# A change to a kernel

A Trainium2 kernel in Tile for eight cores. Each change is traced through the code before it is run; then its result is given, and at the end why.

## The inputs

From the reference program:

~~~python
D_MODEL = 1024
BATCH = 1
SEQ = 512
DEPTH = 2
N_A = DEPTH // 2
N_B = DEPTH - N_A
HG_HEADS = 8
HG_EXPAND = 128
HG_FDIM = HG_HEADS * HG_EXPAND
HG_HEAD_V = D_MODEL // HG_HEADS
HG_CHUNK = 64
DA_HEADS = 8
DA_HEAD_DIM = D_MODEL // (2 * DA_HEADS)
DA_V_DIM = 2 * DA_HEAD_DIM
DA_QDIM = DA_HEADS * 2 * DA_HEAD_DIM
DA_VDIM_TOTAL = DA_HEADS * DA_V_DIM
Q_BLOCK = 128
REL_BUCKETS = 32
REL_MAX_DIST = 128
D_FF = 2816
CONV_W = 3
EPS = 1e-6
kernel_name = 'yoco_hgrn2_diffattn_convffn'
_drawn_inputs = setup_float32
def setup_float32(seed: int = 0) -> dict:
    key = jax.random.key(0)
    ks = jax.random.split(key, 22)
    def nrm(k, shape, scale):
        return jax.random.normal(k, shape, jnp.float32) * scale
    def gain(k, shape):
        return 1.0 + nrm(k, shape, 0.02)
    D = D_MODEL
    return {
        'x': nrm(ks[0], (BATCH, SEQ, D), 1.0),
        'a_w_in': nrm(ks[1], (N_A, D, 3 * HG_FDIM + HG_HEADS * HG_HEAD_V), D ** -0.5),
        'a_w_out': nrm(ks[2], (N_A, HG_HEADS * HG_HEAD_V, D), (HG_HEADS * HG_HEAD_V) ** -0.5),
        'a_gnorm': gain(ks[3], (N_A, HG_HEADS * HG_HEAD_V)),
        'a_lb_logits': nrm(ks[4], (N_A + 1, HG_FDIM), 0.5),
        'b_w_q': nrm(ks[5], (N_B, D, DA_QDIM), D ** -0.5),
        'b_w_o': nrm(ks[6], (N_B, DA_VDIM_TOTAL, D), DA_VDIM_TOTAL ** -0.5),
        'b_lam_q1': nrm(ks[7], (N_B, DA_HEAD_DIM), 0.1),
        'b_lam_k1': nrm(ks[8], (N_B, DA_HEAD_DIM), 0.1),
        'b_lam_q2': nrm(ks[9], (N_B, DA_HEAD_DIM), 0.1),
        'b_lam_k2': nrm(ks[10], (N_B, DA_HEAD_DIM), 0.1),
        'b_subln': gain(ks[11], (N_B, DA_V_DIM)),
        'kv_norm': gain(ks[12], (D,)),
        'kv_w': nrm(ks[13], (D, DA_QDIM + DA_VDIM_TOTAL), D ** -0.5),
        'rel_table': nrm(ks[14], (REL_BUCKETS, DA_HEADS), 0.5),
        'norm_mix': gain(ks[15], (DEPTH, D)),
        'norm_ffn': gain(ks[16], (DEPTH, D)),
        'ffn_w_up': nrm(ks[17], (DEPTH, D, 2 * D_FF), D ** -0.5),
        'ffn_conv_w': nrm(ks[18], (DEPTH, CONV_W, 2 * D_FF), CONV_W ** -0.5),
        'ffn_conv_b': nrm(ks[19], (DEPTH, 2 * D_FF), 0.02),
        'ffn_w_down': nrm(ks[20], (DEPTH, D_FF, D), D_FF ** -0.5),
        'final_norm': gain(ks[21], (D,)),
    }
def setup_float32(seed=0):
    import zlib
    import numpy as np
    out = dict(_drawn_inputs(seed))
    spreads = {}
    factors = {'a_gnorm': 4.178,
     'b_lam_k1': 24.272,
     'b_lam_q2': 21.912,
     'b_lam_k2': 33.955,
     'b_subln': 24.53,
     'kv_norm': 4.083,
     'norm_ffn': 2.907,
     'final_norm': 7.537,
     'b_lam_q1': 8.0,
     'ffn_conv_b': 2.777}
    for name, (base, spread) in spreads.items():
        noise = np.random.default_rng([zlib.crc32(name.encode()), seed]).standard_normal(out[name].shape)
        drawn = base * np.exp(spread * noise) if base else spread * noise
        out[name] = __import__('jax').numpy.asarray(drawn.astype(out[name].dtype))
    for name, factor in factors.items():
        out[name] = (out[name] * factor).astype(out[name].dtype)
    return out
def setup_inputs():
    return {k: jnp.asarray(v).astype(jnp.bfloat16) for k, v in setup_float32(0).items()}
~~~

## The kernel

This version passes the check below. Parts that the changes do not touch are left out, as marked.

~~~python
import math
import numpy as np
import ml_dtypes
from concourse import mybir
import concourse.bass as bass
BF = mybir.dt.bfloat16
F32 = mybir.dt.float32
HF = mybir.dt.float16
U8 = mybir.dt.uint8
ALU = mybir.AluOpType
AF = mybir.ActivationFunctionType
AX = mybir.AxisListType
EPS = 1e-6
GROUPS = [list(range(8))]
LAMBDA_INIT = 0.8 - 0.6 * math.exp(-0.3 * 1)
NEG = -1e30
MS = (128, 128, 96)
R8 = ("core_a", "core_b", "hbm")
def input_shard_spec():
    return {
        "a_gnorm": (None, R8),
        "a_lb_logits": (None, R8),
        "norm_ffn": (None, R8),
        "a_w_out": (None, None, R8),
        "b_w_q": (None, None, R8),
        "b_w_o": (None, None, R8),
        "ffn_w_down": (None, R8, None),
        "rel_table": (None, R8),
    }
def _bucket(n):
    n = max(n, 0)
    if n < 16:
        return n
    v = np.log(np.float32(max(n, 1)) / np.float32(16)) / np.float32(math.log(128 / 16))
    return min(16 + int(np.float32(v) * np.float32(16)), 31)
def _consts():
    eye = np.eye(128, dtype=np.float32)
    anti = eye[::-1].copy()
    s = np.arange(128)
    mask = ((s[:, None] <= s[None, :]) & (s[:, None] // 64 == s[None, :] // 64)).astype(np.uint8)
    onehot = np.zeros((33, 640), np.float32)
    for m in range(640):
        rel = 511 - m
        onehot[_bucket(rel) if rel >= 0 else 32, m] = 1.0
    fold = np.zeros((128, 68), np.float32)
    for p in range(128):
        fold[p, 3 + 4 * (p % 16)] = 1.0
    place = np.zeros((128, 1920), np.float32)
    place[:, 896:1024] = eye
    m4 = (s[:64, None] // 4 == s[None, :64] // 4).astype(np.float32)
    b = lambda a: a.astype(ml_dtypes.bfloat16)
    return dict(eye=b(eye), anti=b(anti), mask=mask, onehot=b(onehot), fold=b(fold), place=b(place), m4=m4)
def kernel(tc, ins, outs):
    nc = tc.nc
    V, A, P, T, SP = nc.vector, nc.scalar, nc.gpsimd, nc.tensor, nc.sync
    C = {k: nc.inline_tensor(v, name="kc_" + k) for k, v in _consts().items()}
    rk = nc.sync.partition_id()
    rkp = nc.gpsimd.partition_id()
    ds = bass.ds
    out_flat = outs[0][0].flatten()
    with (
        tc.sbuf_pool(name="w", bufs=1) as wp,
        tc.sbuf_pool(name="a", bufs=1) as ap_,
        tc.sbuf_pool(name="t", bufs=2) as tp,
        tc.tile_pool(name="dr", bufs=1, space=bass.MemoryType.DRAM) as dr,
        tc.tile_pool(name="psm", bufs=4, space=bass.MemoryType.PSUM) as psm,
        tc.tile_pool(name="pss", bufs=4, space=bass.MemoryType.PSUM) as pss,
    ):
        def mm():
            return psm.tile([128, 512], F32, name="mm", tag="mm")
        def sm():
            return pss.tile([128, 512], F32, name="sm", tag="sm")
        def smb():
            return pss.tile([128, 1024], BF, name="smb", tag="sm")
        xsb = wp.tile([128, 4, 1024], BF, name="xsb", tag="e0")
        xv = ins["x"][0].rearrange("(n p) d -> p n d", p=128)
        ident = wp.tile([128, 128], BF, name="ident")
        stg = wp.tile([24, 128], BF, name="stg")
        stb = wp.tile([6, 128], BF, name="stb")
        stc = wp.tile([16, 352], BF, name="stc")
        win = wp.tile([128, 4, 8, 128], BF, name="win", tag="e2")
        wiv = ins["a_w_in"][0].rearrange("(k p) (s f) -> p s k f", p=128, s=4)
        anti = wp.tile([128, 128], BF, name="anti")
        onehot = wp.tile([33, 640], BF, name="onehot")
        tab = wp.tile([33, 1], BF, name="tab")
        V.memset(tab[:], NEG)
        mask = wp.tile([128, 128], U8, name="mask")
        ones = wp.tile([128, 128], BF, name="ones")
        onesf = wp.tile([128, 256], F32, name="onesf")
        negh = wp.tile([128, 4], F32, name="negh")
        xc = wp.tile([128, 4, 128], BF, name="xc")
        cw = ins["ffn_conv_w"][:, :, :].rearrange("l t (g c) -> (l t g) c", g=2)
        cb = ins["ffn_conv_b"][:, :].rearrange("l (g c) -> (l g) c", g=2)
        lamv = wp.tile([128, 4, 64], BF, name="lamv")
        kvw = ins["kv_w"][:, :].rearrange("d (s c) -> s d c", s=2)
        def wtile(name, tag=None):
            return wp.tile([128, 8, 128], BF, name=name, tag=tag or name)
        def colw(t, src):
            SP.dma_start(out=t[:], in_=src.rearrange("(k p) c -> p k c", p=128))
        wout, wk, wq, wv, wo = wtile("wout", "e3"), wtile("wk"), wtile("wq"), wtile("wv"), wtile("wo")
        wup = [wp.tile([128, 2, 8, 352], BF, name=f"wup{l}") for l in range(2)]
        wdn = [wp.tile([128, 3, 1024], BF, name="wdn0"), None]
        def load_up(l):
            uv = ins["ffn_w_up"][l].rearrange("(k p) (g c) -> p g k c", p=128, g=2)
            for g in range(2):
                SP.dma_start(out=wup[l][:, g], in_=uv[:, g, :, ds(rk * 352, 352)])
        def load_dn(l):
            for j, m in enumerate(MS):
                SP.dma_start(out=wdn[l][0:m, j], in_=ins["ffn_w_down"][l][j * 128 : j * 128 + m, :])
        def load_in(s_):
            SP.dma_start(out=win[:, s_], in_=wiv[:, s_, :, ds(rk * 128, 128)])
        A.dma_start(out=stg[0:16, :], in_=ins["norm_mix"][:, :].rearrange("l (k p) -> (l k) p", p=128))
        A.dma_start(out=stg[16:24, :], in_=ins["kv_norm"][:].rearrange("(k p) -> k p", p=128))
        A.dma_start(out=stb[1:3, :], in_=ins["a_lb_logits"][:, :])
        A.dma_start(out=stb[0:1, :], in_=ins["a_gnorm"][:, :])
        P.dma_start(out=stc[0:12, :], in_=cw[:, ds(rkp * 352, 352)])
        P.dma_start(out=stc[12:16, :], in_=cb[:, ds(rkp * 352, 352)])
        P.dma_start(out=stb[3:4, :], in_=ins["b_subln"][:, :])
        P.dma_start(out=stb[4:6, :], in_=ins["norm_ffn"][:, :])
        identh = wp.tile([128, 128], HF, name="identh")
        epsc = wp.tile([128, 1], F32, name="epsc")
        P.memset(epsc[:], EPS)
        econ = wp.tile([128, 2], F32, name="econ")
        P.memset(econ[:], math.e)
        P.memset(negh[:], -0.5)
        P.memset(ones[:], 1.0)
        P.memset(onesf[:], 1.0)
        SP.dma_start(out=ident[:], in_=C["eye"][:, :])
        with tc.manual_schedule(engines={mybir.EngineType.SP}):
            for n in range(2):
                SP.dma_start(out=xsb[:, n, :], in_=xv[:, n, :])
            load_in(1)
            for n in range(2, 4):
                SP.dma_start(out=xsb[:, n, :], in_=xv[:, n, :])
            load_in(0)
            load_in(2)
            SP.dma_start(out=mask[:], in_=C["mask"][:, :])
            load_in(3)
            SP.dma_start(out=xc[:], in_=xv[:, :, ds(rk * 128, 128)])
            colw(wout, ins["a_w_out"][0])
            load_up(0)
            load_dn(0)
            SP.dma_start(out=onehot[:], in_=C["onehot"][:, :])
            SP.dma_start(out=tab[0:32, :], in_=ins["rel_table"][:, :])
            SP.dma_start(out=anti[:], in_=C["anti"][:, :])
            for i, nm in enumerate(("b_lam_q1", "b_lam_k1", "b_lam_q2", "b_lam_k2")):
                SP.dma_start(out=lamv[:, i, :], in_=ins[nm][0:1, :].to_broadcast([128, 64]))
            colw(wk, kvw[0][:, ds(rk * 128, 128)])
            colw(wq, ins["b_w_q"][0])
            colw(wv, kvw[1][:, ds(rk * 128, 128)])
        fold = wp.tile([128, 68], BF, name="fold")
        m4 = wp.tile([64, 64], F32, name="m4")
        fgain = wp.tile([64, 256], BF, name="fgain")
        fg_src = ins["final_norm"][:].rearrange("(g c) -> g c", g=4)
        fg4 = wp.tile([4, 256], BF, name="fg4")
        sel4 = wp.tile([4, 64], BF, name="sel4")
        csel = nc.inline_tensor(
            (np.arange(4)[:, None] == (np.arange(64)[None, :] % 4)).astype(ml_dtypes.bfloat16), name="kc_sel4"
        )
        H2 = range(2)
        big = [[ap_.tile([128, 8, 256], HF, name=f"rx_{i}{h}") for h in H2] for i in range(5)]
        r_o, r_x1, r_y0, r_x2, r_o2 = big
        r_x3, r_f = r_x1, [r_y0[0], r_x2[0], r_y0[1], r_x2[1]]
        r_y1 = [t[:].rearrange("p (n g) c -> p n (g c)", n=2) for t in r_o]
        s_o, s_x1, s_x2, s_x3 = [[ap_.tile([128, 8, 2], F32, name=f"sx_{i}{h}") for h in H2] for i in range(4)]
        shared = [t for lst in (*big, s_o, s_x1, s_x2, s_x3) for t in lst]
        with tc.collective(replica_groups=GROUPS, shared_outs=[t[:] for t in shared], sems=28) as cc:
            free_sems = list(cc.sems)
            def xchg(dst, src, **pat):
                s = free_sems.pop(0)
                inc = cc.remote_dma_broadcast_einops(dst, src, remote_sem=s, **pat)
                cc.wait_inc(s, inc, acquire=[dst])
            def gather(dst, src):
                xchg(dst[:], src, repeat="R p f -> S p R f")
            def power(ss, n, dt=F32):
                r = tp.tile([128, n], dt, name=f"rs_r{n}", tag=f"rs_r{n}{dt}", bufs=4)
                P.tensor_tensor(r[:], ss, negh[:, 0:n], op=ALU.pow)
                return r
            def mean(ss, dim, n):
                t = tp.tile([128, n], F32, name=f"rs_t{n}", tag=f"rs_t{n}", bufs=3)
                V.tensor_scalar(t[:], ss, 1.0 / dim, EPS, op0=ALU.mult, op1=ALU.add)
                return t
            def bcast(r, n, name):
                ps = sm()
                for i in range(n):
                    T.matmul(ps[:, i * 128 : (i + 1) * 128], lhsT=r[:, i : i + 1].to_broadcast([128, 128]), rhs=ident[:], start=True, stop=True)
                rb = tp.tile([128, n * 128], F32, name=name, tag="rb", bufs=3)
                A.copy(rb[:], ps[:, 0 : n * 128])
                return rb
            def norm_a(recv, both=False):
                t = tp.tile([128, 2], F32, name="tot", tag="tot", bufs=3)
                V.reduce_sum(t[:], recv[:].rearrange("p r n -> p n r"), axis=AX.X)
                r = power(t[:], 2, HF)
                return r, t
            def send_ssq(dst, sq):
                ps = sm()
                for i in range(2):
                    T.matmul(ps[:, i : i + 1], lhsT=sq[:, i * 128 : (i + 1) * 128], rhs=ones[:, 0:1], start=True, stop=True)
                t = tp.tile([128, 2], F32, name="ssend", tag="ssend", bufs=4)
                V.tensor_scalar(t[:], ps[:, 0:2], 1.0 / 1024.0, EPS / 8.0, op0=ALU.mult, op1=ALU.add)
                gather(dst, t[:])
            vec = wp.tile([128, 128], F32, name="vec")
            col = lambda i: vec[:, i : i + 1]
            g0 = vec[:, 0:8]
            gn, subln = col(24), col(27)
            gf = [col(28), col(29)]
            vc = wp.tile([128, 3, 16], F32, name="vc")
            V.memset(vc[:], 0.0)
            convw = lambda l, j, t, g: vc[:, j, l * 6 + t * 2 + g : l * 6 + t * 2 + g + 1]
            convb = lambda l, j, g: vc[:, j, 12 + l * 2 + g : 13 + l * 2 + g]
            hT = wp.tile([128, 8, 512], HF, name="hT", tag="e1")
            ss0 = [tp.tile([128, 2], F32, name=f"ss0{h}", bufs=1) for h in H2]
            rst0, rb0 = [], []
            ld = tp.tile([128, 1], F32, name="ld", bufs=1)
            lt = tp.tile([128, 1], F32, name="lt", bufs=1)
            la = wp.tile([128, 2], F32, name="la")
            lan = wp.tile([128, 1], F32, name="lan")
            scm = []
            for n in range(4):
                s_ = ap_.tile([128, 128], BF, name=f"scm{n}")
                P.memset(s_[:], 0.0)
                scm.append(s_)
            uu = {}
            for j in range(3):
                u = ap_.tile([128, 2, 514], HF, name=f"u{j}")
                P.memset(u[:, :, 0:2], 0.0)
                uu[0, j] = uu[1, j] = u
            qz = [[ap_.tile([128, 256], HF, name=f"qz{h}{c}") for c in range(2)] for h in H2]
            for h in H2:
                for c in range(2):
                    P.memset(qz[h][c][64 * (1 - c) : 64 * (1 - c) + 64, :], 0.0)
            diag = {}
            def make_diag(l, j, g):
                d = diag[l, j, g] = wp.tile([128, 3, 128], BF, name=f"diag{l}{j}{g}")
                for t in range(3):
                    P.tensor_scalar(d[:, t, :], ident[:], convw(l, j, t, g), None, op0=ALU.mult)
            def proj(seg, h):
                ps = mm()
                for k in range(8):
                    T.matmul(ps[:, 0:256], lhsT=win[:, seg, k, :], rhs=hT[:, k, h * 256 : (h + 1) * 256], start=(k == 0), stop=(k == 7))
                return ps
            pts = {}
            def x_t(n):
                pts[n] = smb()
                ptv = pts[n][:].rearrange("p (k t) -> p k t", k=8)
                for k in range(8):
                    T.transpose(ptv[:, k, :], xsb[:, n, k * 128 : (k + 1) * 128], ident[:])
            def x_e(n):
                ptv = pts[n][:].rearrange("p (k t) -> p k t", k=8)
                o_ = hT[:, :, n * 128 : (n + 1) * 128]
                V.tensor_tensor(o_[:, 0:5], ptv[:, 0:5], g0[:, 0:5].unsqueeze(2).to_broadcast([128, 5, 128]), op=ALU.mult)
                for k in range(5, 8):
                    A.activation(o_[:, k], ptv[:, k], AF.Copy, scale=g0[:, k : k + 1])
            def x_s(n):
                sc = ss0[n // 2][:, n % 2 : n % 2 + 1]
                jk = tp.tile([128, 1024], BF, name="junk", tag="junk")
                if n % 2:
                    V.scalar_tensor_tensor(jk[:], xsb[:, n], 1.0, xsb[:, n], op0=ALU.mult, op1=ALU.mult, accum_out=sc)
                else:
                    A.activation(jk[:], xsb[:, n], AF.Square, accum_out=sc)
            r0h = []
            def x_norm(h):
                t = mean(ss0[h][:], 1024.0, 2)
                r16 = power(t[:], 2, HF)
                rst0.append(power(t[:], 2))
                r0h.append(r16)
            th, kk, qs, eq, ek, vv, zq, zg, sgl = [], [], [], [], [], [], [], [], []
            bcum = ap_.tile([128, 512], F32, name="bcum")
            bv_ = bcum[:].rearrange("p (c t) -> p c t", t=64)
            gd = tp.tile([128, 8], F32, name="gd", bufs=1)
            G = wp.tile([128, 8], F32, name="G")
            dmid = []
            def gate_f(h):
                ps = proj(1, h)
                rb0.append(bcast(r0h[h], 2, f"rb0{h}"))
                z = tp.tile([128, 256], F32, name="zf", tag="z", bufs=4)
                V.tensor_tensor(z[:], ps[:, 0:256], rb0[h][:], op=ALU.mult)
                t = ap_.tile([128, 256], F32, name=f"th{h}")
                A.activation(t[:], z[:], AF.Tanh, scale=0.5)
                th.append(t)
            def gate_k(h):
                k_ = ap_.tile([128, 256], HF, name=f"kk{h}")
                V.tensor_scalar(k_[:], th[h][:], lan[:], la[:, 0:1], op0=ALU.mult, op1=ALU.add)
                kk.append(k_)
            zps = {}
            def in_zm(seg, h):
                zps[seg, h] = proj(seg, h)
            def in_ze(seg, h, lst):
                ps = zps[seg, h]
                z = ap_.tile([128, 256], F32, name=f"z{seg}{h}", tag=f"z{seg}{h}")
                V.tensor_tensor(z[:], ps[:, 0:256], rb0[h][:], op=ALU.mult)
                lst.append(z)
            def in_v(h):
                ps = mm()
                for n in range(2):
                    for k in range(8):
                        t0 = h * 256 + n * 128
                        T.matmul(ps[:, n * 128 : (n + 1) * 128], lhsT=hT[:, k, t0 : t0 + 128], rhs=win[:, 2, k, :], start=(k == 0), stop=(k == 7))
                vps_[h] = ps
            vps_ = {}
            def out_v(h):
                ps = vps_[h]
                for n in range(2):
                    v_ = ap_.tile([128, 128], HF, name=f"vv{h}{n}")
                    A.activation(v_[:], ps[:, n * 128 : (n + 1) * 128], AF.Copy, scale=rst0[h][:, n : n + 1])
                    vv.append(v_)
            lfs = []
            def decay_ln(h):
                lf = tp.tile([128, 256], F32, name="lf", tag="lf")
                A.activation(lf[:], th[h][:], AF.Ln, scale=la[:, 0:1], bias=la[:, 1:2])
                lfs.append(lf)
            def decay_scan(h):
                V.tensor_tensor_scan(
                    bcum[:, h * 256 : (h + 1) * 256], onesf[:], lfs[h][:],
                    0.0 if h == 0 else bcum[:, 255:256], op0=ALU.mult, op1=ALU.add,
                )
            def decay_mid(h):
                d = tp.tile([128, 256], F32, name="dd", tag="dd")
                cs = slice(4 * h, 4 * h + 4)
                V.tensor_tensor(d[:].rearrange("p (c t) -> p c t", t=64), bv_[:, cs, :], bv_[:, cs, 31:32].to_broadcast([128, 4, 64]), op=ALU.subtract)
                V.tensor_scalar(d[:], d[:], 85.0, -85.0, op0=ALU.min, op1=ALU.max)
                dmid.append(d)
                a0, a1 = (0, 3) if h == 0 else (3, 7)
                V.tensor_tensor(gd[:, a0:a1], bv_[:, a0 + 1 : a1 + 1, 31], bv_[:, a0:a1, 31], op=ALU.subtract)
            def decay_exp(h):
                d = dmid[h]
                a0, a1 = (0, 3) if h == 0 else (3, 7)
                e2 = ap_.tile([128, 256], BF, name=f"ek{h}")
                A.activation(e2[:], d[:], AF.Exp, scale=-1.0)
                A.activation(G[:, a0:a1], gd[:, a0:a1], AF.Exp)
                e1 = ap_.tile([128, 256], BF, name=f"eq{h}")
                A.activation(e1[:], d[:], AF.Exp)
                eq.append(e1)
                ek.append(e2)
            def silu_q(h):
                q_ = ap_.tile([128, 256], HF, name=f"qs{h}")
                A.activation(q_[:], zq[h][:], AF.Silu)
                qs.append(q_)
            def silu_g(h):
                sg = ap_.tile([128, 256], HF, name=f"sgl{h}")
                A.activation(sg[:], zg[h][:], AF.Silu)
                sgl.append(sg)
            x0 = wp.tile([128, 512], F32, name="x0")
            xg0 = wp.tile([128, 512], F32, name="xg0")
            def own_x():
                pt = smb()
                for n in range(4):
                    T.transpose(pt[:, n * 128 : (n + 1) * 128], xc[:, n, :], ident[:])
                A.copy(x0[:], pt[:, 0:512])
                A.activation(xg0[:], pt[:, 0:512], AF.Copy, scale=gf[0])
            state = [None, None]
            qe, ke, hops, sbs, kts = {}, {}, {}, {}, {}
            def recur_k(h):
                ke[h] = tp.tile([128, 256], BF, name="ke", tag="ke")
                V.tensor_tensor(ke[h][:], kk[h][:], ek[h][:], op=ALU.mult)
            def recur_t(h):
                for n in range(2):
                    pk = smb()
                    T.transpose(pk[:, 0:128], ke[h][:, n * 128 : (n + 1) * 128], ident[:])
                    kt = kts[2 * h + n] = tp.tile([128, 128], BF, name="kt", tag="kt")
                    V.tensor_copy(kt[:], pk[:, 0:128])
            def recur_s(gnn):
                recur_c(2 * gnn)
                recur_c(2 * gnn + 1)
            def recur_c(gc):
# ... lines 366 to 370 left out
                    U = tp.tile([128, 128], F32, name="U", tag="U", bufs=7)
# ... lines 372 to 376 left out
                    Sb = sbs[gc] = tp.tile([128, 128], BF, name="Sb", tag="Sb", bufs=7)
                    A.activation(Sb[:], U[:], AF.Copy, scale=G[:, gc : gc + 1])
            def recur_q(h):
                qe[h] = tp.tile([128, 256], BF, name="qe", tag="qe")
                V.tensor_tensor(qe[h][:], qs[h][:], eq[h][:], op=ALU.mult)
                hops[h] = mm()
                ps = scp[h] = sm()
                for n in range(2):
                    sl = slice(n * 128, (n + 1) * 128)
                    T.matmul(ps[:, sl], lhsT=ke[h][:, sl], rhs=qe[h][:, sl], start=True, stop=True)
            scp = {}
            def recur_m(h):
                for n in range(2):
                    V.copy_predicated(scm[2 * h + n][:], mask[:], scp[h][:, n * 128 : (n + 1) * 128])
            def recur_o(h):
                ops = hops[h]
                for n in range(2):
                    gnn = 2 * h + n
                    sl = slice(n * 128, (n + 1) * 128)
                    T.matmul(ops[:, sl], lhsT=vv[gnn][:], rhs=scm[gnn][:], start=True, stop=False)
                    for c in range(2):
                        gc = 2 * gnn + c
                        if gc > 0:
                            cs = slice(n * 128 + c * 64, n * 128 + c * 64 + 64)
                            T.matmul(ops[:, cs], lhsT=sbs[gc - 1][:], rhs=qe[h][:, cs], start=False, stop=(c == 1))
            def recur_out(h):
                og = ap_.tile([128, 256], HF, name=f"og{h}", tag=f"og{h}")
                V.scalar_tensor_tensor(og[:], hops[h][:, 0:256], gn, sgl[h][:], op0=ALU.mult, op1=ALU.mult)
                gather(r_o[h], og[:])
                sq = tp.tile([128, 256], BF, name="sq", tag="sq")
                A.activation(sq[:], hops[h][:, 0:256], AF.Square)
                return lambda: send_ssq(s_o[h], sq)
            vecb = wp.tile([128, 24], F32, name="vecb")
            def foldw(w, c0):
                for k in range(0, 8, 2):
                    P.tensor_tensor(w[:, k : k + 2, :].bitcast(HF), w[:, k : k + 2, :], vecb[:, c0 + k : c0 + k + 2].unsqueeze(2).to_broadcast([128, 2, 128]), op=ALU.mult)
            x1 = [ap_.tile([128, 256], F32, name=f"x1{h}") for h in H2]
            rbo, xs1 = {}, {}
            def mix_norm(h):
                rbo[h] = norm_a(s_o[h])[0]
            def mix(h, mid=None):
                ps = mm()
                for k in range(8):
                    T.matmul(ps[:, 0:256], lhsT=wout[:, k, :], rhs=r_o[h][:, k, :], start=(k == 0), stop=(k == 7))
                if mid:
                    mid()
                rb = bcast(rbo[h], 2, f"rbo{h}")
                t1 = tp.tile([128, 256], F32, name="t1", tag="t1")
                V.tensor_tensor(t1[:], ps[:, 0:256], rb[:], op=ALU.mult)
                xs = xs1[h] = ap_.tile([128, 256], HF, name=f"xs1{h}")
                V.scalar_tensor_tensor(xs[:], t1[:], gf[0], xg0[:, h * 256 : (h + 1) * 256], op0=ALU.mult, op1=ALU.add)
                gather(r_x1[h], xs[:])
                return t1
            def mix_x(h, t1):
                V.tensor_tensor(x1[h][:], t1[:], x0[:, h * 256 : (h + 1) * 256], op=ALU.add)
                sq = tp.tile([128, 256], BF, name="sq", tag="sq")
                A.activation(sq[:], x1[h][:], AF.Square)
                return lambda: send_ssq(s_x1[h], sq)
            rbf, hhs = {}, {}
            def ffn_norm(l, h, rs):
                rbf[l, h] = norm_a(rs)[0]
            ups = {}
            def up(l, h, j, g, ev=True):
                m = MS[j]
                rx = (r_x1, r_x3)[l][h]
                if g == 0:
                    ups[j] = mm()
                psv = ups[j][:].rearrange("p (g t) -> p g t", g=2)
                if g == 1 and j == 0:
                    rbf[l, h] = bcast(rbf[l, h], 2, f"rbf{l}{h}")
                for k in range(8):
                    T.matmul(psv[0:m, g, :], lhsT=wup[l][:, g, k, j * 128 : j * 128 + m], rhs=rx[:, k, :], start=(k == 0), stop=(k == 7))
                if g == 1 and ev:
                    up_e(l, h, j)
            def up_e(l, h, j):
                    m = MS[j]
                    psv = ups[j][:].rearrange("p (g t) -> p g t", g=2)
                    u, rb = uu[l, j], rbf[l, h]
                    V.tensor_tensor(u[0:m, :, 2 + h * 256 : 258 + h * 256], psv[0:m], rb[0:m].unsqueeze(1).to_broadcast([m, 2, 256]), op=ALU.mult)
            def conv(l, h, j, pe=False):
                m, u = MS[j], uu[l, j]
                t0 = h * 256
                hj = ap_.tile([128, 256], HF, name=f"hh{l}{h}{j}", tag=f"hh{h}{j}")
                hhs[l, h, j] = hj
                sg = tp.tile([128, 256], HF, name="sgf", tag="sgf", bufs=3)
                cp = sm()
                cpv = cp[:].rearrange("p (g t) -> p g t", g=2)
                for g in range(2 if pe else 1):
                    for t in range(3):
                        T.matmul(cpv[0:m, g, :], lhsT=diag[l, j, g][0:m, t, 0:m], rhs=u[0:m, g, t0 + t : t0 + t + 256], start=(t == 0), stop=(t == 2))
                if pe:
                    A.activation(sg[0:m], cpv[0:m, 0, :], AF.Silu, bias=convb(l, j, 0)[0:m])
                    V.scalar_tensor_tensor(hj[0:m], cpv[0:m, 1, :], convb(l, j, 1)[0:m], sg[0:m], op0=ALU.add, op1=ALU.mult)
                    return
                c = tp.tile([128, 256], F32, name="cv", tag="cv", bufs=3)
                cl = tp.tile([128, 256], HF, name="cl", tag="cl", bufs=3)
                A.activation(c[0:m], u[0:m, 1, t0 : t0 + 256], AF.Identity, scale=convw(l, j, 0, 1)[0:m], bias=convb(l, j, 1)[0:m])
                for t in (1, 2):
                    o_ = cl if t == 2 else c
                    V.scalar_tensor_tensor(o_[0:m], u[0:m, 1, t0 + t : t0 + t + 256], convw(l, j, t, 1)[0:m], c[0:m], op0=ALU.mult, op1=ALU.add)
                A.activation(sg[0:m], cpv[0:m, 0, :], AF.Silu, bias=convb(l, j, 0)[0:m])
                V.tensor_tensor(hj[0:m], cl[0:m], sg[0:m], op=ALU.mult)
            x2 = [ap_.tile([128, 256], F32, name=f"x2{h}") for h in H2]
            ysa = wp.tile([128, 2, 8, 256], HF, name="ysa", tag="e0")
            pd0 = {}
            def down0_a(h, mid=None):
                pd0[h] = [mm() for _ in range(4)]
                for s2 in range(4):
                    if mid and s2 == 2:
                        mid()
                    psv = pd0[h][s2][:].rearrange("p (g t) -> p g t", g=2)
                    for si in range(2):
                        for j in (0, 1):
                            c0 = (2 * s2 + si) * 128
                            T.matmul(psv[:, si, :], lhsT=wdn[0][0 : MS[j], j, c0 : c0 + 128], rhs=hhs[0, h, j][0 : MS[j]], start=(j == 0 and si == 0), stop=False)
# ... lines 492 to 504 left out
            bt = wp.tile([128, 512], BF, name="bt")
            brow = wp.tile([1, 640], BF, name="brow")
            nlam = wp.tile([128, 1], F32, name="nlam")
            sgain = wp.tile([128, 1], F32, name="sgain")
            def attn_params():
                for c0, w_ in ((0, 512), (512, 128)):
                    ps = sm()
                    T.matmul(ps[0:1, 0:w_], lhsT=tab[:], rhs=onehot[:, c0 : c0 + w_], start=True, stop=True)
                    V.tensor_copy(brow[:, c0 : c0 + w_], ps[0:1, 0:w_])
                bdr = dr.tile([1, 640], BF, name="bdr")
                SP.dma_start(out=bdr[:], in_=brow[:])
                base = bdr[:]
                SP.dma_start(out=bt[:], in_=bass.AP(tensor=base.tensor, offset=base.offset, ap=[[1, 128], [1, 512]]))
            ls = tp.tile([128, 2], F32, name="ls", bufs=1)
            le = tp.tile([128, 2], F32, name="le", bufs=1)
            def attn_lam_a():
                lp = tp.tile([128, 2, 64], F32, name="lp", bufs=1)
                lv4 = lamv[:].rearrange("p (a b) c -> p a b c", b=2)
                V.tensor_tensor(lp[:], lv4[:, :, 0, :], lv4[:, :, 1, :], op=ALU.mult)
                V.reduce_sum(ls[:], lp[:], axis=AX.X)
                V.tensor_scalar(sgain[:], subln, 1.0 - LAMBDA_INIT, 0.0, op0=ALU.mult, op1=ALU.add)
            lsc = wp.tile([128, 1], F32, name="lsc")
            leps = wp.tile([128, 1], F32, name="leps")
            def attn_lam_b():
                P.tensor_tensor(le[:], econ[:], ls[:], op=ALU.pow)
            def attn_lam_c():
                P.tensor_tensor(nlam[:], le[:, 1:2], le[:, 0:1], op=ALU.subtract)
                P.tensor_scalar(nlam[:], nlam[:], LAMBDA_INIT, 0.0, op0=ALU.subtract, op1=ALU.add)
                P.tensor_tensor(leps[:], nlam[:], nlam[:], op=ALU.mult)
                P.tensor_scalar(leps[:], leps[:], 1.0, 0.0, op0=ALU.add, op1=ALU.add)
                P.tensor_tensor(lsc[:], leps[:], negh[:, 0:1], op=ALU.pow)
                P.tensor_tensor(nlam[:], nlam[:], lsc[:], op=ALU.mult)
                P.tensor_tensor(leps[:], lsc[:], lsc[:], op=ALU.mult)
                P.tensor_scalar(leps[:], leps[:], EPS, 1e-30, op0=ALU.mult, op1=ALU.max)
            def sum0(h):
# ... lines 540 to 542 left out
                xs = ap_.tile([128, 256], HF, name=f"xs2{h}")
                V.tensor_tensor(xs[:], ps[:, 0:256], x1[h][:], op=ALU.add)
                gather(r_x2[h], xs[:])
                def rest():
                    V.tensor_tensor(x2[h][:], ps[:, 0:256], x1[h][:], op=ALU.add)
                    sq = tp.tile([128, 256], BF, name="sq", tag="sq")
                    A.activation(sq[:], x2[h][:], AF.Square)
                    return lambda: send_ssq(s_x2[h], sq)
                return rest
            kT = wp.tile([128, 512], HF, name="kT")
# ... lines 553 to 555 left out
            WKV = {}
            def attn_norm(h):
                ra[h] = norm_a(s_x2[h], True)
            akq = {}
            def attn_k(h):
                rx = r_x2[h]
                wk_ = wk[:].bitcast(HF)
                ps = akq[h] = mm()
                for k in range(8):
                    T.matmul(ps[:, 0:256], lhsT=wk_[:, k, :], rhs=rx[:, k, :], start=(k == 0), stop=(k == 7))
            def attn_q(h):
                rx = r_x2[h]
                wq_ = wq[:].bitcast(HF)
                ps = akq[h]
                for k in range(8):
                    T.matmul(ps[:, 256:512], lhsT=wq_[:, k, :], rhs=rx[:, k, :], start=(k == 0), stop=(k == 7))
            rav = {}
            rbq = {}
            def attn_bc(h):
                r16, t_ = ra[h]
                rbq[h] = bcast(r16, 2, f"rba{h}")
                rav[h] = power(t_[:], 2)
            def attn_kqe(h):
                ps, rb = akq[h], rbq[h]
                for c in range(2):
                    pr = slice(64 * c, 64 * c + 64)
                    V.tensor_tensor(qz[h][c][pr, :], ps[pr, 256:512], rb[pr, :], op=ALU.mult)
                V.tensor_tensor(kT[:, h * 256 : (h + 1) * 256], ps[:, 0:256], rb[:], op=ALU.mult)
            avp = {}
            def attn_pv(h):
                rx = r_x2[h]
                ps = avp[h] = sm()
                for n in range(2):
                    for k in range(8):
                        T.matmul(ps[:, n * 128 : (n + 1) * 128], lhsT=rx[:, k, n * 128 : (n + 1) * 128], rhs=wv[:].bitcast(HF)[:, k, :], start=(k == 0), stop=(k == 7))
            def attn_pve(h):
                for n in range(2):
                    v_ = ap_.tile([128, 128], HF, name=f"av{h}{n}")
                    A.activation(v_[:], avp[h][:, n * 128 : (n + 1) * 128], AF.Copy, scale=rav[h][:, n : n + 1])
                    av.append(v_)
            sav = {}
            def attn_s(h, n):
                i = 2 * h + n
                W = (i + 1) * 128
                sps = [mm(), mm()]
                mx = tp.tile([128, 2], F32, name="mx", tag="mx")
                l_ = tp.tile([128, 2], F32, name="l_", tag="l_")
                pe = []
                for c in range(2):
# ... lines 605 to 607 left out
                    p_ = tp.tile([128, 512], HF, name=f"pe{c}", tag=f"pe{c}")
# ... lines 609 to 611 left out
            def attn_t(h, n):
                attn_dg(h, n)
                attn_tm(h, n)
            def attn_dg(h, n):
                pe, l_ = sav[h, n]
                dg = [tp.tile([128, 128], HF, name=f"dg{c}", tag=f"dg{c}") for c in range(2)]
                rl = tp.tile([128, 2], F32, name="rl", tag="rl")
                V.reciprocal(rl[:], l_[:])
                V.tensor_scalar(dg[0][:], identh[:], rl[:, 0:1], lsc[:], op0=ALU.mult, op1=ALU.mult)
                V.tensor_scalar(dg[1][:], identh[:], rl[:, 1:2], nlam[:], op0=ALU.mult, op1=ALU.mult)
                sav[h, n] = pe, dg
            def attn_tm(h, n):
                i = 2 * h + n
                W = (i + 1) * 128
# ... lines 626 to 628 left out
                    js = slice(j * 128, (j + 1) * 128)
                    for c in range(2):
                        T.matmul(aps[:, js], lhsT=pe[c][:, js], rhs=dg[c][:], start=(c == 0), stop=(c == 1))
                aT = tp.tile([128, 512], HF, name="aT", tag="aT")
                h_ = W if i == 0 else W // 2
                V.tensor_copy(aT[:, 0:h_], aps[:, 0:h_])
                if h_ < W:
                    A.copy(aT[:, h_:W], aps[:, h_:W])
                sav[h, n] = aT
            def attn_v(h, n):
                i = 2 * h + n
                aT = sav[h, n]
                if n == 0:
                    avo[h] = sm()
                for j in range(i + 1):
                    T.matmul(avo[h][:, n * 128 : (n + 1) * 128], lhsT=av[j][:], rhs=aT[:, j * 128 : (j + 1) * 128], start=(j == 0), stop=(j == i))
            aosq = {}
            def attn_osq(h):
                sq = aosq[h] = tp.tile([128, 256], BF, name="sq", tag="sq")
                A.activation(sq[:], avo[h][:, 0:256], AF.Square)
            def attn_out(h):
                o = avo[h][:, 0:256]
                sq = aosq[h]
                ps = sm()
                T.matmul(ps[:, 0:256], lhsT=ones[:], rhs=sq[:], start=True, stop=True)
                lg = tp.tile([128, 256], F32, name="lg", tag="lg")
                A.activation(lg[:], ps[:, 0:256], AF.Ln, scale=1.0 / 128.0, bias=leps[:])
                A.activation(lg[:], lg[:], AF.Exp, scale=-0.5)
                og = ap_.tile([128, 256], HF, name=f"og2{h}")
                V.scalar_tensor_tensor(og[:], o, sgain[:], lg[:], op0=ALU.mult, op1=ALU.mult)
                gather(r_o2[h], og[:])
            def attn_x(h):
                g2 = ap_.tile([128, 256], F32, name=f"xg2{h}", tag=f"z3{h}")
                A.activation(g2[:], x2[h][:], AF.Copy, scale=gf[1])
                xg2[h] = g2
            def attn_proj(h):
                ps = mm()
                for k in range(8):
                    T.matmul(ps[:, 0:256], lhsT=wo[:, k, :], rhs=r_o2[h][:, k, :], start=(k == 0), stop=(k == 7))
                xs = ap_.tile([128, 256], HF, name=f"xs3{h}")
                V.scalar_tensor_tensor(xs[:], ps[:, 0:256], gf[1], xg2[h][:], op0=ALU.mult, op1=ALU.add)
                gather(r_x3[h], xs[:])
                def rest():
                    xb = ap_.tile([128, 256], HF, name=f"x3b{h}")
                    V.tensor_tensor(xb[:], ps[:, 0:256], x2[h][:], op=ALU.add)
                    x3b[h] = xb
                    sq = tp.tile([128, 256], BF, name="sq", tag="sq")
                    A.activation(sq[:], xb[:], AF.Square)
                    return lambda: send_ssq(s_x3[h], sq)
                return rest
            ysb = wp.tile([128, 2, 2, 1024], HF, name="ysb", tag="e1")
            def down1(h):
                ys = ysb[:, h]
                m = MS[2]
                pd = {}
                def lead(n, c):
                    cs = slice(c * 512, (c + 1) * 512)
                    ts = slice(n * 128, (n + 1) * 128)
                    ps = pd[n, c] = mm()
                    T.matmul(ps[:], lhsT=x3b[h][:, ts], rhs=place[:, cs], start=True, stop=False)
                    for j in range(2):
                        T.matmul(ps[:], lhsT=hhs[1, h, j][0 : MS[j], ts], rhs=wdn[1][0 : MS[j], j, cs], start=False, stop=False)
                def last(n, c):
                    cs = slice(c * 512, (c + 1) * 512)
                    ts = slice(n * 128, (n + 1) * 128)
                    T.matmul(pd[n, c][:], lhsT=hhs[1, h, 2][0:m, ts], rhs=wdn[1][0:m, 2, cs], start=False, stop=True)
                    if c:
                        A.copy(ys[:, n, cs], pd[n, c][:])
                        xchg(r_y1[h][:, n, :], ys[:, n, :], rearrange="R (S i) c -> S (R i) c")
                    else:
                        V.tensor_copy(ys[:, n, cs], pd[n, c][:])
                return lead, last
            fin = {}
            def final_a(q):
                h, n = divmod(q, 2)
                ps = sm()
                for g in range(4):
                    T.matmul(ps[0:64, 0:256], lhsT=fold[:, 3 - g : 67 - g], rhs=r_y1[h][:, n, g * 256 : (g + 1) * 256], start=(g == 0), stop=(g == 3))
                jk = tp.tile([64, 256], BF, name="jk3", tag="jk3")
                fs = tp.tile([64, 1], F32, name="fs", tag="fs")
                A.activation(jk[:], ps[0:64, 0:256], AF.Square, accum_out=fs[:])
                fin[q] = ps, fs
            def final_b(q, act):
                ps, fs = fin[q]
                rf = tp.tile([64, 1], F32, name="fr", tag="fr")
                fin[q] = ps, rf
                p2 = sm()
                T.matmul(p2[0:64, 0:1], lhsT=m4[:], rhs=fs[:], start=True, stop=True)
                if act:
                    A.activation(rf[:], p2[0:64, 0:1], AF.Ln, scale=1.0 / 1024.0, bias=epsc[0:64])
                    A.activation(rf[:], rf[:], AF.Exp, scale=-0.5)
                else:
                    t = tp.tile([64, 1], F32, name="ft", tag="ft")
                    V.tensor_scalar(t[:], p2[0:64, 0:1], 1.0 / 1024.0, EPS, op0=ALU.mult, op1=ALU.add)
                    P.tensor_tensor(rf[:], t[:], negh[0:64, 0:1], op=ALU.pow)
            def final_c(q):
                ps, rf = fin[q]
                fo = ap_.tile([64, 256], HF, name=f"fo{q}")
                V.scalar_tensor_tensor(fo[:].bitcast(BF), ps[0:64, 0:256], rf[:], fgain[:], op0=ALU.mult, op1=ALU.mult)
                xchg(r_f[q][0:64], fo[:], repeat="R p f -> S p R f")
                SP.dma_start(
                    out=out_flat.rearrange("(q r p c) -> q p r c", q=4, r=8, p=64)[q], in_=r_f[q][0:64].bitcast(BF)
                )
            wsrc = wp.tile([128, 512], BF, name="wsrc")
            V.memset(wsrc[:], 0.0)
            def warm(n):
                ps = mm()
                for i in range(n):
                    T.matmul(ps[:], lhsT=ident[:], rhs=wsrc[:], start=True, stop=True)
            def conv_cols():
                vps = smb()
                for j, m in enumerate(MS):
                    T.transpose(vps[0:m, j * 16 : j * 16 + 16], stc[:, j * 128 : j * 128 + m], ident[0:16, 0:16])
                V.tensor_copy(vc[:, 0:2, :].rearrange("p j c -> p (j c)"), vps[:, 0:32])
                V.tensor_copy(vc[0:96, 2, :], vps[0:96, 32:48])
            def param_cols():
                vps = smb()
                T.transpose(vps[:, 0:24], stg[:], ident[0:24, 0:24])
                V.tensor_copy(vec[:, 0:24], vps[:, 0:24])
                P.tensor_copy(identh[:], ident[:])
            def param_cols2():
                vps = smb()
                T.transpose(vps[:, 0:6], stb[:], ident[0:6, 0:6])
                V.tensor_copy(vec[:, 24:30], vps[:, 0:6])
                V.tensor_tensor(ld[:], col(25), col(26), op=ALU.subtract)
                A.activation(lt[:], ld[:], AF.Tanh, scale=0.5)
                V.tensor_scalar(la[:, 0:1], lt[:], -0.25, 0.25, op0=ALU.mult, op1=ALU.add)
                V.tensor_scalar(la[:, 1:2], la[:, 0:1], -1.0, 1.0, op0=ALU.mult, op1=ALU.add)
                V.tensor_scalar(lan[:], la[:, 0:1], -1.0, 0.0, op0=ALU.mult, op1=ALU.add)
            def kv_gain():
                V.tensor_copy(vecb[:], vec[:, 0:24])
                V.tensor_scalar(vecb[:, 8:16], vecb[:, 8:16], 0.125, 0.0, op0=ALU.mult, op1=ALU.add)
            def late_loads():
                V.tensor_copy(wo[0:1, 0, 0:1], xs1[1][0:1, 0:1])
                colw(wo, ins["b_w_o"][0])
                load_up(1)
                load_dn(1)
                SP.dma_start(out=place[:], in_=C["place"][:, ds((7 - rk) * 128, 1024)])
                SP.dma_start(out=fold[:], in_=C["fold"][:, :])
                SP.dma_start(out=m4[:], in_=C["m4"][:, :])
                SP.dma_start(out=fg4[:], in_=fg_src)
                SP.dma_start(out=sel4[:], in_=csel[:, :])
            ET = mybir.EngineType
            with tc.manual_schedule(engines={ET.PE, ET.DVE, ET.Activation, ET.Pool, ET.SP}):
                param_cols()
                x_t(0)
                x_t(1)
                x_s(0)
                x_e(0)
                x_s(1)
                x_e(1)
                x_norm(0)
                x_t(2)
                x_t(3)
                x_s(2)
                x_e(2)
                x_s(3)
                x_e(3)
                x_norm(1)
                gate_f(0)
                gate_f(1)
                param_cols2()
                kv_gain()
                A.preload_act_table_set("natural_log_exp_and_others")
                in_zm(0, 0)
                conv_cols()
                for j in range(3):
                    make_diag(0, j, 0)
                for j in range(2):
                    make_diag(1, j, 0)
                in_ze(0, 0, zq)
                gate_k(0)
                in_zm(0, 1)
                decay_ln(0)
                decay_scan(0)
                decay_mid(0)
                in_ze(0, 1, zq)
                gate_k(1)
                decay_ln(1)
                in_v(0)
                in_v(1)
                decay_scan(1)
                out_v(0)
                decay_exp(0)
                out_v(1)
                recur_k(0)
                in_zm(3, 0)
                in_zm(3, 1)
                decay_mid(1)
                recur_t(0)
                decay_exp(1)
                A.preload_act_table_set("silu_and_others")
                in_ze(3, 0, zg)
                silu_q(0)
                recur_s(0)
                recur_q(0)
                recur_c(2)
                silu_g(0)
                recur_m(0)
                recur_o(0)
                recur_k(1)
                in_ze(3, 1, zg)
                recur_t(1)
                silu_q(1)
                q0 = recur_out(0)
                recur_c(3)
                silu_g(1)
                own_x()
                recur_c(4)
                recur_c(5)
                q0()
                recur_q(1)
                recur_s(3)
                recur_m(1)
                recur_o(1)
                mix_norm(0)
                q1 = recur_out(1)
                t10 = mix(0, q1)
                q0 = mix_x(0, t10)
                warm(3)
                mix_norm(1)
                t11 = mix(1, q0)
                ffn_norm(0, 0, s_x1[0])
                q1 = mix_x(1, t11)
                up(0, 0, 0, 0)
                q1()
                attn_params()
                attn_lam_a()
                attn_lam_b()
                up(0, 0, 0, 1)
                ffn_norm(0, 1, s_x1[1])
                foldw(wk, 16)
                foldw(wq, 8)
                foldw(wv, 16)
                attn_lam_c()
                place = wp.tile([128, 1024], BF, name="place", tag="e3")
                wdn[1] = wp.tile([128, 3, 1024], BF, name="wdn1", tag="e2")
                late_loads()
                up(0, 0, 1, 0)
                conv(0, 0, 0)
                up(0, 0, 1, 1)
                up(0, 0, 2, 0)
                conv(0, 0, 1)
                up(0, 0, 2, 1)
                up(0, 1, 0, 0)
                conv(0, 0, 2)
                up(0, 1, 0, 1)
                down0_a(0)
                down0_b(0)
                make_diag(1, 2, 0)
                make_diag(1, 2, 1)
                up(0, 1, 1, 0)
                conv(0, 1, 0)
                up(0, 1, 1, 1)
                up(0, 1, 2, 0)
                conv(0, 1, 1)
                q0 = sum0(0)()
                up(0, 1, 2, 1)
                q0()
                down0_a(1, lambda: (attn_norm(0), conv(0, 1, 2)))
                A.preload_act_table_set("natural_log_exp_and_others")
                down0_b(1)
                attn_bc(0)
                attn_k(0)
                attn_q(0)
                attn_kqe(0)
                attn_pv(0)
                q1 = sum0(1)
                attn_pve(0)
                attn_s(0, 0)
                attn_s(0, 1)
                q1 = q1()
                attn_t(0, 0)
                q1()
                attn_k(1)
                attn_t(0, 1)
                attn_x(0)
                attn_norm(1)
                attn_q(1)
                attn_v(0, 0)
                attn_v(0, 1)
                attn_osq(0)
                attn_bc(1)
                attn_kqe(1)
                attn_pv(1)
                attn_out(0)
                attn_pve(1)
                attn_s(1, 0)
                attn_s(1, 1)
                warm(3)
                attn_dg(1, 0)
                q0 = attn_proj(0)
                attn_tm(1, 0)
                warm(2)
                attn_dg(1, 1)
                q0 = q0()
                attn_tm(1, 1)
                attn_v(1, 0)
                q0()
                warm(1)
                attn_v(1, 1)
                attn_osq(1)
                warm(1)
                ffn_norm(1, 0, s_x3[0])
                attn_out(1)
                attn_x(1)
                A.preload_act_table_set("silu_and_others")
                up(1, 0, 0, 0)
                up(1, 0, 0, 1)
                up(1, 0, 1, 0)
                q1 = attn_proj(1)
                conv(1, 0, 0)
                ps = sm()
                T.matmul(ps[0:64, 0:256], lhsT=sel4[:], rhs=fg4[:], start=True, stop=True)
                V.tensor_copy(fgain[:], ps[0:64, 0:256])
                up(1, 0, 1, 1)
                q1 = q1()
                up(1, 0, 2, 0)
                q1()
                conv(1, 0, 1)
                up(1, 0, 2, 1)
                ffn_norm(1, 1, s_x3[1])
                up(1, 1, 0, 0)
                conv(1, 0, 2)
                up(1, 1, 0, 1)
                lead, last = down1(0)
                lead(0, 0)
                lead(0, 1)
                last(0, 0)
                last(0, 1)
                lead(1, 0)
                last(1, 0)
                lead(1, 1)
                last(1, 1)
                up(1, 1, 1, 0)
                conv(1, 1, 0)
                up(1, 1, 1, 1)
                final_a(0)
                up(1, 1, 2, 0)
                conv(1, 1, 1)
                final_b(0, False)
                up(1, 1, 2, 1)
                final_a(1)
                final_c(0)
                lead, last = down1(1)
                conv(1, 1, 2, True)
                A.preload_act_table_set("natural_log_exp_and_others")
                lead(0, 0)
                final_b(1, False)
                lead(0, 1)
                last(0, 0)
                last(0, 1)
                final_c(1)
                lead(1, 0)
                last(1, 0)
                lead(1, 1)
                last(1, 1)
                for q in (2, 3):
                    final_a(q)
                    final_b(q, True)
                    final_c(q)
~~~

## The check

Each version is built for the chip and then run in the instruction-level simulator with its race detector on. The run must end, and the outputs must be finite and agree with the reference within bounds. A version can fail by a data race, a semaphore race, a deadlock, NaN or inf, wrong values, a read of memory that it has not written, or a refusal by the build. The simulator fills memory that was never written with NaN and refuses most reads of bytes that still belong to an earlier tile. Tile gives a tile its slot at its first write; tiles of one tag take their slots in the order in which the code first writes them, while other ready work may be reordered; a deadlock over slots is found when the kernel is built.

## Change 1, to the kernel above

~~~diff
--- before.py
+++ after.py
@@ -147,7 +147,6 @@
                 SP.dma_start(out=lamv[:, i, :], in_=ins[nm][0:1, :].to_broadcast([128, 64]))
             colw(wk, kvw[0][:, ds(rk * 128, 128)])
             colw(wq, ins["b_w_q"][0])
-            colw(wv, kvw[1][:, ds(rk * 128, 128)])
         fold = wp.tile([128, 68], BF, name="fold")
         m4 = wp.tile([64, 64], F32, name="m4")
         fgain = wp.tile([64, 256], BF, name="fgain")
@@ -759,7 +758,8 @@
                 V.tensor_copy(vecb[:], vec[:, 0:24])
                 V.tensor_scalar(vecb[:, 8:16], vecb[:, 8:16], 0.125, 0.0, op0=ALU.mult, op1=ALU.add)
             def late_loads():
-                V.tensor_copy(wo[0:1, 0, 0:1], xs1[1][0:1, 0:1])
+                V.tensor_copy(wv[0:1, 0, 0:1], xs1[1][0:1, 0:1])
+                colw(wv, kvw[1][:, ds(rk * 128, 128)])
                 colw(wo, ins["b_w_o"][0])
                 load_up(1)
                 load_dn(1)
@@ -840,22 +840,24 @@
                 recur_q(1)
                 recur_s(3)
                 recur_m(1)
+                mix_norm(0)
+                t10 = mix(0)
                 recur_o(1)
-                mix_norm(0)
                 q1 = recur_out(1)
-                t10 = mix(0, q1)
                 q0 = mix_x(0, t10)
-                warm(3)
+                q1()
+                q0()
+                warm(2)
                 mix_norm(1)
-                t11 = mix(1, q0)
                 ffn_norm(0, 0, s_x1[0])
+                up(0, 0, 0, 0)
+                t11 = mix(1)
+                up(0, 0, 0, 1)
                 q1 = mix_x(1, t11)
-                up(0, 0, 0, 0)
                 q1()
                 attn_params()
                 attn_lam_a()
                 attn_lam_b()
-                up(0, 0, 0, 1)
                 ffn_norm(0, 1, s_x1[1])
                 foldw(wk, 16)
                 foldw(wq, 8)
~~~

### Trace

1. The hunks, in order.
 - Hunk 1 removes `colw(wv, kvw[1][...])` from the early SP block. It touches tile `wv` ([128, 8, 128] BF, its own tag).
 - Hunk 2, in `late_loads`, drops the one-element DVE write to `wo`, puts one on `wv`, and adds `colw(wv, ...)` on SP ahead of `colw(wo, ...)`.
 - Hunk 3 moves `mix_norm(0)` and `mix(0)` before `recur_o(1)`, calls `q1()` and `q0()` directly, cuts `warm(3)` to `warm(2)`, and places `up(0, 0, 0, 0)` and `up(0, 0, 0, 1)` around `mix(1)`. Tags touched include `mm`, `sm`, `rb`, `sq`, `t1`, `tot`, `ssend`.

2. Hunk 1: who else writes `wv` once the early load is gone? The printed writers of `wv` are `foldw`, the DVE copy in `late_loads`, and the new `colw(wv, ...)` there. The calls after the diff read `foldw(wk, 16)`, `foldw(wq, 8)`, `foldw(wv, 16)`, `attn_lam_c()`, then the `place` and `wdn[1]` tiles, then `late_loads()`. The diff moves neither `foldw(wv, 16)` nor `late_loads()`. So the fold comes before the load.

3. `foldw(wv, 16)` by hand. The loop runs k = 0, 2, 4, 6. Each trip issues `P.tensor_tensor(w[:, k : k + 2, :].bitcast(HF), w[:, k : k + 2, :], vecb[...], op=ALU.mult)`. At k = 0 the input is `wv[:, 0:2, :]`, 256 bf16 columns on 128 partitions. No earlier instruction wrote those bytes. k = 4 reads `wv[:, 4:6]` and k = 6 reads `wv[:, 6:8]`, also unwritten. The other input, `vecb[:, 16:24]`, comes from `kv_gain` and is sound.

4. Could dependency tracking place the late DMA ahead of the fold? Tile derives its edges from the traced order of accesses, and here the fold's read and write come first. The DVE copy and the DMA are later writers of the same bytes, so they wait for the fold. Pool, DVE and SP are also under `manual_schedule`. The order therefore stands on every schedule: four Pool reads of a tile that no instruction has filled. Its tag is its own, so no earlier tile's release is at issue; the bytes are simply unwritten.

5. What follows, if the read were tolerated? The DMA later puts raw bf16 weights into `wv`, without the `kv_norm` gain. `attn_pv` then reads `wv[:].bitcast(HF)`, taking bf16 bit patterns as fp16. Values would be wrong, but this lies far behind the read in step 3.

6. Hunk 2, `wo`: does losing the DVE write leave it unwritten? `colw(wo, ins["b_w_o"][0])` fills all 128 x 8 x 128 elements, and `attn_proj` reads it afterwards. The copy only delayed that DMA behind `xs1[1]`. `wo` keeps its own tag, so the loss closes there. The new copy's source `xs1[1]` is set in `mix(1)`, which still precedes `late_loads`.

7. Hunk 3: is the input of the moved `mix(0)` available? It needs `r_o[0]`, sent by `recur_out(0)`, and `s_o[0]`, sent by the earlier `q0()` just before `recur_q(1)`. Both sends precede `mix_norm(0)` on every core, so no core waits for something it sends only afterwards.

8. PSUM slots, `mm`, 4 of them. In order of first write come the bank of `mix(0)`, `hops[1]` (in `recur_o(1)`), `warm(2)`, `ups[0]`, and the bank of `mix(1)`. The fifth reuses the first's slot after `t1` has been read; that DVE read precedes `recur_out(1)` and waits on nothing later. `hops[1]` is read by DVE and ScalarE in `recur_out(1)`. No slot cycle appears.

9. SBUF rotations and sends. `sq` has two slots: `recur_out(1)` and `mix_x(0)` hold them, then `q1()` and `q0()` read them before `mix_x(1)` takes the next. `t1` has two slots for `t10` and `t11`. `up(0, 0, 0, 0)` reads `r_x1[0]`, sent inside `mix(0)`. `ffn_norm(0, 0, s_x1[0])` follows `q0()`, which sends it, and `up(0, 0, 0, 1)` broadcasts that result before its eviction. Each `gather` still pops its own semaphore, and the number of calls is unchanged.

10. Weighing. The reordering in hunk 3 holds in the printed lines; the hidden part of `recur_c` is untouched. The certain fault is `foldw(wv, 16)` reading `wv` before `late_loads` first fills it. It precedes the wrong-value consequence of step 5, and a NaN downstream would be only its symptom. The forecast is a read of never-written memory at the first fold of `wv`.

Verdict before the run: it reads memory that it has not written, or goes out of bounds (chance of passing: 2 in 100).

### Result

The version read memory that it had not written, or went out of bounds.

~~~text
concourse.bass_interp.WorkerFailure: Worker process crashed during simulation: 2 (exit code 1), 3 (exit code 1), 4 (exit code 1), 5 (exit code 1), 6 (exit code 1), 7 (exit code 1), 8 (exit code 1)
Worker 2 raised RuntimeError: Attempt to read data for sbuf tensor wv_134 (id: 24) accessed memory that's uninitialized
(The other workers' errors are in this exception's `raised`, and on stderr.)
~~~

## Trying a fix

Steps 2 and 3 of the trace found this fault: the message's uninitialized `wv_134` (id 24), raised by worker 2, is `wv` in `foldw(wv, 16)`, called ahead of the load in `late_loads`. The fold must follow that load and precede `attn_pv(0)`.

~~~diff
--- before.py
+++ after.py
@@ -862,9 +862,9 @@
                 foldw(wk, 16)
                 foldw(wq, 8)
-                foldw(wv, 16)
                 attn_lam_c()
                 place = wp.tile([128, 1024], BF, name="place", tag="e3")
                 wdn[1] = wp.tile([128, 3, 1024], BF, name="wdn1", tag="e2")
                 late_loads()
+                foldw(wv, 16)
                 up(0, 0, 1, 0)
                 conv(0, 0, 0)
~~~

The four Pool folds now read `wv` after its DMA and finish before `attn_pv(0)` reads it. Pool waits for that DMA, which waits only for `xs1[1]` through the DVE copy, all traced earlier, so no cycle forms. No tile or byte is added. The remaining risk is a second fault in the reordering around `mix(0)`, which the early read may have hidden; its slots and sends look sound. Chance of passing: 88 in 100.

The patched version passed the check.

The run confirms that `wv` is now filled before `foldw(wv, 16)`, and that the reordered `mix(0)` passes in the simulator; the patched version was not run on a chip. The patch cures the fault. Later Pool work, such as `make_diag(1, 2, 0)`, now stands behind this load. "Waits only for `xs1[1]`" is false: both SP DMAs of `attn_params` are issued first. The fold could stand later, before `attn_pv(0)`.

## Why change 1 failed

The deciding rule is the check's own: a version can fail by a read of memory that it has not written, and here the Pool `tensor_tensor` read of `wv` does. Before the change, the early `colw(wv, kvw[1][:, ds(rk * 128, 128)])` stood ahead of the fold and protected it. A chip would be harmed too (not run): the code would fold leftover bytes, then overwrite them with raw bf16 weights that `attn_pv` reads through `.bitcast(HF)`, without the gain.

The trace in hindsight. The forecast was right, by the right cause. Step 3 decided it, with step 2 giving the order. Recounted, k = 0, 2, 4, 6 gives four reads of 2 x 128 = 256 columns each, covering all eight blocks. The message confirms the tensor; it does not print the instruction, but the repair moves only the fold and passes, so the fold is the reader, and its first trip comes first in Pool's order.

One phrase of step 8 is false: the bank of `mix(0)` is free once DVE has read it to write `t1`, not after `t1` has been read, and `mix_x(0)` still reads `t1` after `recur_out(1)`. Its finding of no slot cycle stands. Steps 7 to 9, on the reordered `mix`, slots and sends, are supported by the patched version, which keeps that reordering and passed in the simulator. The value consequence in step 5 is gone there as well, since the fold now follows the load. Part of `recur_c` is left out, but nothing decisive rested on it.

To carry over. When a load is moved later into a helper, list every reader and in-place rewrite of that tile between the old place and the new one, and check that each still follows the load.
